# A change to a kernel

A Trainium2 kernel in raw Bass. Each change is traced through the code before it is run; then its result is given, and at the end why.

## The inputs

From the reference program:

~~~python
D_MODEL = 2048
BATCH = 1
SEQ = 256
DEPTH = 2
DEC_BATCH = 8
DEC_SEQ = 1
PAST_LEN = 256
PAGE_SIZE = 128
HS = 64
D_A = D_MODEL // 2
H_A = D_A // HS
R_W = 64
R_A = 64
R_V = 32
GN_EPS = 64e-5
HD = 64
D_B = D_MODEL // 2
H_B = D_B // HD
G_KV = 4
R_Q = H_B // G_KV
KV_W = G_KV * HD
CMP_LEN = 32
CMP_STRIDE = 16
CMP_HID = 128
SEL_LEN = 64
N_TOP = 16
WIN = 512
Q_BLOCK = 32
NUM_BUCKETS = 32
MAX_DIST = 128
SCALE = HD ** -0.5
A_COLS = 4 * D_A + R_W + R_A
B_COLS = 2 * D_B + 6 * KV_W + 3 * H_B
IN_COLS = A_COLS + B_COLS + 2 * D_MODEL
ALPHA = (2 * DEPTH) ** 0.25
BETA = (8 * DEPTH) ** -0.25
LN_EPS = 1e-5
NEG = -1e30
kernel_name = 'hybrid_rwkv7_nsa_decoder_step'
~~~

The reference program's inputs, by name, type and shape:

~~~text
x_prompt: float32 [1, 256, 2048]
x_sample: float32 [8, 1, 2048]
cache_kv: float32 [2, 20, 128, 4, 4, 64]
cache_win_kv: float32 [2, 8, 256, 2, 4, 64]
state_wkv: float32 [2, 8, 16, 64, 64]
state_shift: float32 [2, 8, 4224]
page_table: int32 [8, 2]
w_in: float32 [2, 2048, 11952]
mu_shift: float32 [2, 4224]
rw_w0: float32 [2, 1024]
rw_w2: float32 [2, 64, 1024]
rw_a0: float32 [2, 1024]
rw_a2: float32 [2, 64, 1024]
rw_kk: float32 [2, 1024]
rw_ka: float32 [2, 1024]
rw_rk: float32 [2, 16, 64]
rw_gn_g: float32 [2, 1024]
rw_gn_b: float32 [2, 1024]
rw_v0: float32 [1, 1024]
rw_v1: float32 [1, 1024, 32]
rw_v2: float32 [1, 32, 1024]
cmp_w1: float32 [2, 2, 2048, 128]
cmp_b1: float32 [2, 2, 128]
cmp_w2: float32 [2, 2, 128, 64]
cmp_b2: float32 [2, 2, 64]
rel_bias: float32 [32, 16]
w_up_a: float32 [2, 1024, 2048]
w_up_b: float32 [2, 1024, 2048]
w_out: float32 [2, 2048, 2048]
ln_g: float32 [2, 2048]
ln_b: float32 [2, 2048]
~~~

## The kernel

This version passes the check below. Parts that the changes do not touch are left out, as marked.

~~~python
import math
from contextlib import ExitStack
import numpy as np
import concourse.bass as bass
from concourse import mybir
F32 = mybir.dt.float32
I32 = mybir.dt.int32
ALU = mybir.AluOpType
ACT = mybir.ActivationFunctionType
AX = mybir.AxisListType
P = 128
D = 2048
KT = D // P
SEQ, NB = 256, 8
T = SEQ + NB
DEPTH = 2
HD = 64
NG, NH = 4, 16
R0, K0, V0, LO, Z0 = 0, 8, 16, 24, 25
Q0, KV0, GL, ZB0 = 33, 41, 53, 54
A_TILES = 33
H_TILES = 62
C = 64
NCH = SEQ // C
NPAIR = 8
NQUAD = NPAIR // 2
LEVELS = 5
NBLK = 15
NSQ = NB + 1
CMP_N = 2 * NSQ * 16
UNITS = 8
KEYS = SEQ + 1
A_COLS = 4224
GL_COL = 6784
TAIL_COL = GL_COL + 48
NEG = -1e30
ALPHA = (2 * DEPTH) ** 0.25
LN_EPS, GN_EPS = 1e-5, 64e-5
DECAY = -math.exp(-0.5)
SCALE = HD ** -0.5
MU, PW0, PA0, PKK, PKA, PRK, PGG, PGB, PV0 = 0, 33, 41, 49, 57, 65, 73, 81, 89
LNG, LNB, CB1, B2K = 97, 113, 129, 131
N_PAR = 132
OM, W0H, A0H, V0H, KA1 = 0, 33, 41, 49, 57
N_DER = 66
EPS = 65
HEAD = 12
SPLIT = 12
SPLIT_LAST = 10
IDENT, ONES, BLOCK = 0, 1, 2
N_MATS = 3
SMALL_C = N_MATS * P
STRICT, INCL, LV0, EYE, LV0T = 0, 1, 2, 8, 9
N_SMALL = 10
SCAN_C = SMALL_C + N_SMALL * C
SEL_W = 98 + P
SELT_C = SCAN_C + SEQ + 2 + SEL_W
MASK_C = SELT_C + 2 * P
N_CONST = MASK_C + NB
TILES = ([("lo", LO)] + [("kv", KV0 + i) for i in range(8, 12)] + [("gl", GL)] + [("q", Q0 + i) for i in range(8)]
         + [("zb", ZB0 + i) for i in range(8)] + [("gb", i) for i in range(16)] + [("ga", i) for i in range(8)])
N_TILES = len(TILES)
EARLY = 20
MAIN = ([("v", V0 + i) for i in range(8)] + [("k", K0 + i) for i in range(8)] + [("r", R0 + i) for i in range(8)]
        + [("z", Z0 + i) for i in range(8)] + [("kv", KV0 + i) for i in range(8)])
MAINS = len(MAIN) // 2
K_PAIR, R_PAIR, KV_PAIR = 4, 8, 16
NORM_PAIR = 10
LAST_ODD, EVENS = MAINS - 1 - MAINS % 2, (MAINS + 1) // 2
PAIRED = [("ga", i) for i in range(8, 16)] + [("up", i // 2 + i % 2 * 8) for i in range(16)] + [("out", i) for i in range(16)]
GATES, UPS, PAIRS = 4, 8, 8
OUTS = GATES + UPS
BOTH = OUTS + PAIRS
HALF = T // 2
BLK = KT // 2
QK = BLK // 2
PRODUCTS = 7
UNITS_OF_PAIR = PRODUCTS * BLK
HEAD_AT, HVAR_AT = 28, 48
X_PARTS = [0, 2, 4, 8, 12]
FIRST = {}
for number, (kind, _) in enumerate(TILES):
    FIRST.setdefault(kind, number)
GB_AT = [*range(V0, V0 + 9), KV0 + 6, KV0 + 7, KV0 + 10, KV0 + 11, GL, KV0, KV0 + 1]
BEHIND = {"low": 16, "bon": 4, "a1": 11, "tok": 7}
# ... lines 86 to 89 left out
BEHIND_MIX = {"v0": 4, "v1": 4, "v2": 4, "v3": 4, "vec": 101, "mu": 5, "mu2": 3, "sq": 0, "var": 10, "gbc": 5, "bc2": 5,
# ... lines 91 to 100 left out
    for L in range(DEPTH):
# ... lines 102 to 112 left out
UPTO = plan()
def bucket(d):
    if d < 16:
        return max(d, 0)
    return min(31, 16 + int(math.log(d / 16) / math.log(8) * 16 + 1e-9))
def constants():
# ... lines 119 to 125 left out
    scan = np.tile((np.arange(SEQ) % C != 0)[None], (P, 1))
# ... lines 127 to 133 left out
    def __init__(self, sem, rounds):
        self.sem, self.value, self.passed, self.names = sem, {}, [0], []
        for it, names in enumerate(rounds):
            for name in names.split():
                self.names.append((it, name))
                self.value[it, name] = len(self.names)
            self.passed.append(len(self.names))
        self.k = 0
    def done(self, ins, it, name):
        assert self.names[self.k] == (it, name), ((it, name), self.names[self.k])
        self.k += 1
        ins.then_inc(self.sem, 1)
def hybrid_trunk(nc, ins, outs):
# ... lines 147 to 149 left out
    with ExitStack() as ctx:
        def sb(name, shape, dt=F32):
            return ctx.enter_context(nc.sbuf_tensor(name, shape, dt))
        def sem(name):
            return ctx.enter_context(nc.semaphore(name))
        XT = sb("XT", [P, KT, T])
        H = sb("H", [P, H_TILES, T])
        WT = sb("WT", [P, 2, KT, P])
        CM = sb("CM", [P, N_CONST])
        PICK = sb("PICK", [48, 96])
        TOEP = sb("TOEP", [P, NH, 2 * P])
        BS = sb("BS", [P, KEYS + NBLK])
        PT = sb("PT", [P, DEPTH, N_PAR])
        PD = sb("PD", [P, DEPTH, N_DER])
        SHT = sb("SHT", [P, DEPTH, A_TILES, NB])
        SHO = sb("SHO", [P, A_TILES, NB + 1])
        VF = sb("VF", [P, 8, T])
        VT = sb("VT", [P, 3, 4 * P])
        GT = sb("GT", [P, 2, 48])
        GS = sb("GS", [P, 3, NB])
        KCT = sb("KCT", [P, 2, NSQ * NBLK])
        KNVC = sb("KNVC", [P, NSQ * 4 * HD])
        KN = KNVC[:, 0:8 * T].rearrange("p (t n) -> p t n", n=T)
        VC = KNVC[:, 0:8 * HD].rearrange("p (i n) -> p i n", n=4 * HD)
# ... lines 174 to 177 left out
        PAGES = sb("PAGES", [1, 2 * NB], I32)
        ARENA_N = 11860
        ARENA = sb("ARENA", [P, ARENA_N])
        used = [0]
        def fresh():
            used[0] = 0
        def take(rows, *shape):
            n = int(np.prod(shape))
            a = ARENA[0:rows, used[0]:used[0] + n]
            used[0] += n
            assert used[0] <= ARENA_N, used
            if len(shape) == 2:
                a = a.rearrange("p (a b) -> p a b", b=shape[1])
            if len(shape) == 3:
                a = a.rearrange("p (a b c) -> p a b c", b=shape[1], c=shape[2])
            return a
        PB = ctx.enter_context(nc.psum_tensor("PB", [P, 8, 512], F32))
        def cm(i, n=1):
            return CM[:, i * P:(i + n) * P]
        def small(i, n=1):
            return CM[:, SMALL_C + i * C:SMALL_C + (i + n) * C]
        SCAN = CM[:, SCAN_C:SCAN_C + SEQ]
        ROWOK = CM[:, SCAN_C + SEQ:SCAN_C + SEQ + 1]
        ident = cm(IDENT)
        def to_row(k):
            at = SELT_C - SEL_W + 98 - 2 * (k // 4)
            return slice(32 * (k % 4), 32 * (k % 4) + 32), CM[:, at:at + 32]
        def from_row(k):
            j, v = k % 4, k // 4
            return slice(32 * j, 32 * j + 32), CM[32 * j:32 * j + 32, SELT_C + v * P:SELT_C + v * P + P]
        MASK = CM[:, MASK_C:MASK_C + NB]
        fresh()
        TLO, VV1, SQ = take(P, T), take(P, T), take(P, 8, T)
        RN = take(P, T)
        used[0] -= 9 * T
        AR = take(P, 2 * NCH, 2 * C).rearrange("p q (x n) -> p q x n", x=2)
        BT, KTT, VS, GP = take(P, 2, SEQ), take(P, 2, SEQ), take(P, 2, T), take(P, 2 * NCH, C + 1)
        ST = take(P, 4, C).rearrange("p (i w) n -> p i w n", w=2)
        at_chunks = used[0]
        TH, AV = (take(P, 2 * n, T).rearrange("p (i w) n -> p i w n", w=2) for n in (3, 2))
        LW, CS, GI = take(P, 2, T), take(P, 2, SEQ), take(P, 2, SEQ)
        TMP, BB, KP, RK = (take(P, 2, T) for _ in range(4))
        KF = RK
        used[0] = at_chunks + 6528
        SV = take(P, 6, C)
        YL = [VT[:, j, :].rearrange("p (q n) -> p q n", n=C) for j in range(3)] + [take(P, 2 * NCH, C)]
# ... lines 224 to 226 left out
        XX, YY, LM = take(P, 4 * NCH, C), take(P, 2 * NCH, C), take(P, 2 * NCH, C)
        TOK = take(P, 6, NCH * C).rearrange("p (i w) (c n) -> p i w c n", w=2, n=C)
        LT = take(P, 2 * NCH, C)
        RS, US, STD = take(P, 2, C), take(P, 2, C), take(P, 2, C)
# ... lines 231 to 234 left out
        CTX = take(P, NSQ * 2, 8, NG * 8)
# ... lines 236 to 240 left out
        HX, HY, HT = take(P, 2, 270), take(P, 2, 270), take(P, 2, 270)
        fresh()
        SS = [(take(P, 4, P), take(P, 4, 2 * P)) for _ in range(3)]
        PTS, PCT, VCP = take(P, 2, 2, 3 * P), take(P, NG, SEQ), take(P, 4 * HD)
        SCA = ARENA[:, used[0] - 2816:used[0] - 1792].rearrange("p (g t r n) -> p g t r n", t=2, r=4, n=32)
        NMC, RSC, CGC = (take(P, 2, NG, 4) for _ in range(3))
        NM, RSM, CG = ([take(P, 2, 4) for _ in range(3)] for _ in range(3))
# ... lines 248 to 251 left out
        KTS = [a.rearrange("p (m r t n) -> p m r t n", r=2, t=2, n=KEYS) for a in slots]
        SVS = [a[:, 0:NB // 2 * 1024].rearrange("p (m i n) -> p m i n", i=4, n=256) for a in slots]
        fresh()
        TZB = take(P, 8, T)
        used[0] = slot
        QZ = take(P, NB * 2, 32).rearrange("p (b t) n -> p b t n", t=2)
        SAS, SCS, SNEW = take(P, 2, KEYS), take(P, 16), take(P, 2, NB)
        NMS, RSS, RRS, CGS, GSR = (take(P, 3) for _ in range(5))
        GSM = take(P, 3, NB)
        PTZ = take(P, 4 * NB, 32).rearrange("p (i b) n -> p i b n", b=NB)
        PCZ, PNT, OS = take(P, NB, 32), take(NB, 2, P), take(P, 256)
        assert used[0] <= at_att
        fresh()
        LSQ = H[:, V0:V0 + KT, :]
        LST, LSUM = take(P, T), take(P, T)
        LMA, LDA, LDQ, LVA = (take(P, T) for _ in range(4))
        at_last = used[0]
        take(P, T + 2)
        FT = take(P, 2, T + 2)
# ... lines 271 to 273 left out
        PW = [[block_of(queries, 0), block_of(queries, BLK * P), block_of(KNVC, 0), block_of(KNVC, BLK * P)],
              [WT[:, 0, 0:BLK, :], WT[:, 0, BLK:KT, :], WT[:, 1, 0:BLK, :], WT[:, 1, BLK:KT, :]]]
        spare = flat(H[:, ZB0:ZB0 + 8, :])
        MW = [[block_of(queries, 0), block_of(queries, BLK * P), block_of(spare, 0), block_of(spare, BLK * P)], PW[1]]
        UWA = [queries[:, 0:KT * P].rearrange("p (h n) -> p h n", h=2), WT[:, 0].rearrange("p (h k) n -> p h (k n)", h=2)]
        UWB = [KNVC[:, 0:KT * P].rearrange("p (h n) -> p h n", h=2), WT[:, 1].rearrange("p (h k) n -> p h (k n)", h=2)]
        at_up = ARENA_N - 4 * BLK * HALF
        UT = ARENA[:, at_up:ARENA_N].rearrange("p (i k n) -> p i k n", i=4, n=HALF)
        OT = ARENA[:, at_up - 4 * BLK * HALF:at_up].rearrange("p (i k n) -> p i k n", i=4, n=HALF)
        MT = OT
        assert used[0] <= at_up - 4 * BLK * HALF
        XGS = ARENA[:, at_up:at_up + (KT - 1) * (T + 2)].rearrange("p (k n) -> p k n", n=T + 2)
        XGL = ARENA[:, at_last:at_last + T + 2]
        scaled_x = lambda k, n=T + 2: XGS[:, k, 0:n] if k < KT - 1 else XGL[:, 0:n]
        OS1, OS3, OS2, OS4 = (block_of(flat(TOEP), i * BLK * P) for i in range(4))
        FA, FB = flat(VT)[:, 0:2 * T], flat(VT)[:, 2 * T:4 * T]
        FM = [FA, FB]
        FU = [flat(VT)[:, 4 * T + h * HALF:4 * T + (h + 1) * HALF] for h in range(2)]
# ... lines 292 to 307 left out
        S = {}
        def steps(phase, rounds, **engines):
            for e, names in engines.items():
                S[phase + "_" + e] = Steps(sem(phase + "_" + e), [names(i) if callable(names) else names for i in range(rounds)])
# ... lines 312 to 314 left out
        steps("par", 1, v="om half ka eps")
        steps("low", DEPTH, v=" ".join(f"kk{i}" for i in range(8)) + " max rs kn kn2", a=lambda L: " ".join(f"sq{i}" for i in range(8)) + " lo" + (" vv" if L else "") + " sqrt", t=lambda L: ("vv " if L else "") + "ss bc bc2")
        steps("rw", DEPTH * NQUAD,
              t="low bon a1 tok " + " ".join(f"y{j} z{j}" for j in lv) + " " + " ".join(f"r{c} u{c} s{c} o{c}" for c in ch),
              a="th exp sv lt tok " + " ".join(f"y{j}" + (" tokb" if j == 1 else "") for j in lv) + " " + " ".join(f"r{c} u{c}" for c in ch),
              v=lambda it: ("lw one gate cum kb kf kp rk at rt bt kt " + ("vd vg vm " if it >= NQUAD else "") + "bon g40 g41 x0 x1 x2 lm1 "
                            + " ".join(f"lm{j + 1} z{j}" for j in range(1, LEVELS)) + f" z{LEVELS} st " + " ".join(f"d{c} s{c} o{c}" for c in ch)))
        steps("yl", DEPTH, p="zero")
        steps("mix", DEPTH, a="half tanh gates pick", t="v0 v1 v2 v3 gates pick", v="gl gate")
        steps("mixv", DEPTH, a="v0 v1 v2 v3")
        steps("rs", DEPTH, t="vec y", v="vec " + " ".join(f"m1{h} sa{h} w{h} m2{h} s1{h} m3{h} s2{h} m4{h} y{h}" for h in range(2)) + " y2 out")
        steps("gn", DEPTH, t="mu mu2 var bc bc2", v="yc yc2 eps rs yn yn2 aff bon sz out", a="sq sq2 tanh sqrt")
        steps("cm", DEPTH * 2, a="ctx th", t="h out", v="x0 x x2 x3 x4 g out")
        steps("cb", DEPTH, t="sc pt", v="zero add max sub sum rc cg ok ps", a="exp pt")
        steps("sc", DEPTH * UNITS, t="s0 s1 s", v="add max", a="exp")
        steps("pv", DEPTH * UNITS, t="pt0 pt1 o", v="rc cg ps", a="pt0 pt1")
        steps("po", DEPTH * UNITS, v="o")
# ... lines 332 to 337 left out
        steps("gp", DEPTH * GATES, t="st1 st2 st3 st4p st4", v="f11 v y fin", a="c d u tanh")
        steps("gt", DEPTH, v="t1 t3 t2 t4")
        steps("ut", DEPTH, v="t1a t3a t2a t4a t1b t3b t2b t4b")
        steps("up", DEPTH * UPS, t="st1a st1b st2a st2b st3 p4a st4a p4b st4b", v="f11a f11b va vb ya yb fa fb ga gb sum",
              a="ca cb da db ua ub")
        steps("xa", DEPTH, a="scale")
        steps("xg", DEPTH - 1, a=" ".join(f"x{k}" for k in range(KT)))
        steps("ft", DEPTH - 1, a="t0 t1", v="mean c0 n0 lo whole c1 n1")
        steps("op", DEPTH * PAIRS, t="st1 st2 st3 st4p st4", v="a11 d1 a22 d2 a21 b22 d3")
        steps("os", DEPTH * BOTH, v="s2 s4", p=lambda it: "s1 s3" if it % BOTH else "s3 s1")
        steps("ot", DEPTH, v="t1a t3a t2a t4a t1b t3b t2b t4b t1c t3c t2c t4c t1d t3d t2d t4d")
        sums_and_heads = " ".join(f"sum{i}" for i in range(1, HEAD)) + " hm hc0 sum12 sum13 hc1 hc2 ycb0 ycb1 d e "
        steps("ln", DEPTH, t="head hvar mu var",
              v=lambda L: sums_and_heads + ("yca0 yca1 rs yn0 yn1 yn2 yca2 yn3 yn4 " + " ".join(f"aff{i}" for i in range(SPLIT, KT)) if L + 1 < DEPTH
                                            else "mean yca0 yca1 rs yn0 yn1 yn2 yn4 " + " ".join(f"aff{i}" for i in (*range(12, KT), *range(SPLIT_LAST, 12)))),
              a=lambda L: "hq0 hq1 hq2 hv sq0 sq1 sqrt " + " ".join(f"aff{i}" for i in range(SPLIT if L + 1 < DEPTH else SPLIT_LAST)),
              p=lambda L: "" if L + 1 < DEPTH else "yca1 yca2 yn3")
        parts = [(0, 1), (1, 4), (4, 8), (8, 12), (12, 16)]
        stores = [(0, 3), (3, 6), (6, 8), (12, 16), (8, 10), (10, 12)]
        def step(key, it, name):
            return S[key].sem, S[key].value[it, name]
        def on(eng, key, it, name):
            eng.wait_ge(*step(key, it, name))
        def before(eng, key, it):
            if S[key].passed[it]:
                eng.wait_ge(S[key].sem, S[key].passed[it])
        def mark(key, it, ins, name):
            S[key].done(ins, it, name)
        def parts_of(a, j):
            return a.rearrange("p (b two m) -> p b two m", two=2, m=2 ** j)
        def left(a, j):
            return parts_of(a, j)[:, :, 0, :]
        def right(a, j):
            return parts_of(a, j)[:, :, 1, :]
        def packed_half(a, j):
            return a.rearrange("p (b m) -> p b m", m=2 ** j)
        def projected(eng, L, kind, i=0):
            if kind == "r":
                eng.wait_ge(*step("mm_v", L * MAINS + R_PAIR + i // 2, "mix" + "ab"[i % 2]))
                return
            if kind == "kv" and i < 8:
                eng.wait_ge(*step("mp_a", L * MAINS + KV_PAIR + i // 2, "om"))
                return
            n = L * N_TILES + FIRST[kind] + (i - 8 if kind == "kv" else i)
            eng.wait_ge(tile_out[n % 2], n // 2 + 1)
        def all_projected(eng, L, kind, i):
            n = L * N_TILES + FIRST[kind] + i
            eng.wait_ge(tile_out[n % 2], n // 2 + 1)
            eng.wait_ge(tile_out[1 - n % 2], (n - 1) // 2 + 1)
        def pairs_in_slots(mains, boths):
            return mains * (MAINS // 2) + boths * (BOTH // 2)
        def loads_of_slot(L, i, u):
            return u + 1 + pairs_in_slots(L + (i > 1), L)
        def main_loaded(eng, L, m, b):
            if m % 2:
                before_it = L * N_TILES // 2 + 1 + pairs_in_slots(L, L)
                eng.wait_ge(w_in_slot[b // 2][b % 2], 16 * (before_it + m // 2 + 1))
            else:
                eng.wait_ge(w_in_main[b], 16 * (L * EVENS + m // 2 + 1))
        def pair_step(L, g, name):
            if g < GATES:
                return step("gp_t", L * GATES + g, name)
            if g < OUTS:
                return step("up_t", L * UPS + g - GATES, {"st2": "st2b", "st3": "st3", "st4": "st4b"}[name])
            return step("op_t", L * PAIRS + g - OUTS, name)
        def pair_loaded(eng, L, g, b):
            if g % 2:
                eng.wait_ge(w_in_slot[b // 2][b % 2], 16 * ((L + 1) * N_TILES // 2 + pairs_in_slots(L + 1, L) + g // 2 + 1))
            else:
                eng.wait_ge(w_in_pair[b], 16 * (L * BOTH // 2 + g // 2 + 1))
        def a_tile(L, kind, t):
            return VF[:, t - V0, :] if kind == "v" and L == 0 else H[:, t, :]
        block = ctx.enter_context(nc.Block())
        @block.sync
        def _(sp):
            def load_x(q):
                i, j = X_PARTS[q], (X_PARTS + [KT])[q + 1]
                sp.dma_start(XT[:, i:j, :], x_t[:, i:j, :]).then_inc(d_x[q], 16)
            def load_quarter(q):
                for s in range(2):
                    sp.dma_start(WT[:, s, 4 * q:4 * q + 4, :], w_all[0, s, :, 4 * q:4 * q + 4, :]).then_inc(w_first[s][q], 16)
            def load_block(L, g, b):
                done = w_in_slot[b // 2][b % 2] if g % 2 else w_in_pair[b]
                sp.dma_start(PW[g % 2][b], w_all[L, N_TILES + 2 * MAINS + 2 * g + b // 2, :, BLK * (b % 2):BLK * (b % 2) + BLK, :]).then_inc(done, 16)
            def load_main(L, m, b):
                done = w_in_slot[b // 2][b % 2] if m % 2 else w_in_main[b]
                sp.dma_start(MW[m % 2][b], w_all[L, N_TILES + 2 * m + b // 2, :, BLK * (b % 2):BLK * (b % 2) + BLK, :]).then_inc(done, 16)
# ... lines 425 to 495 left out
            for n in range(2, DEPTH * N_TILES):
# ... lines 497 to 512 left out
                elif i == 2:
                    load_mains(L)
                    sp.wait_ge(*step("mp_t", last, "st1"))
                    sp.wait_ge(*step("ms_p", last, "s3"))
                    sp.wait_ge(*step("ms_v", last, "s4"))
                elif i == 3:
                    sp.wait_ge(*step("mp_t", last, "st4p"))
                elif i > 3:
                    sp.wait_ge(tile_done[s], u)
# ... lines 522 to 524 left out
            for i, j in stores:
                if j <= SPLIT_LAST:
                    sp.wait_ge(*step("ln_a", DEPTH - 1, f"aff{j - 1}"))
                else:
                    sp.wait_ge(*step("ln_v", DEPTH - 1, f"aff{j - 1}"))
                sp.dma_start(y_t[:, i:j, :], XT[:, i:j, :]).then_inc(st_y, 16)
            sp.wait_ge(st_y, 16 * len(stores))
        @block.gpsimd
        def _(po):
            def dma(out, in_, s):
                po.dma_start(out, in_).then_inc(s, 16)
# ... lines 536 to 566 left out
            for L in range(DEPTH):
# ... lines 568 to 592 left out
                def load_pages(kd):
                    for b in range(NB):
                        for pg in range(2):
                            page = po.value_load(PAGES[0:1, b * 2 + pg:b * 2 + pg + 1], min_val=0, max_val=n_phys - 1)
                            dma(CTX[:, 2 * b + pg, :, :], c_cmp[L, page, kd], d_page)
# ... lines 598 to 611 left out
                def load_keys(b):
                    slot = KTS[b % 2][:, b // 2]
                    for pg in range(2):
                        page = po.value_load(PAGES[0:1, b * 2 + pg:b * 2 + pg + 1], min_val=0, max_val=n_phys - 1)
                        dma(slot[:, 0, :, pg * P:pg * P + P], c_sel[L, page, :, 0:2, :], d_att[b % 2])
                    dma(slot[:, 1, :, 0:SEQ], c_win[L, b, :, 0:2, :], d_att[b % 2])
# ... lines 618 to 636 left out
                for g in range(1, BOTH):
# ... lines 638 to 645 left out
                        two = lambda a: a.rearrange("p (h k) n -> p h (k n)", h=2)
                        mark("os_p", L * BOTH + g, add(two(OS1), half(wb, 0), half(wb, 1), ALU.add), "s1")
                        pair_loaded(po, L, g, 0)
                        pair_loaded(po, L, g, 1)
                        mark("os_p", L * BOTH + g, add(two(OS3), half(wa, 0), half(wb, 0), ALU.subtract), "s3")
                    else:
                        mark("os_p", L * BOTH + g, add(OS1, w[2], w[3], ALU.add), "s1")
                        pair_loaded(po, L, g, 0)
                        mark("os_p", L * BOTH + g, add(OS3, w[0], w[2], ALU.subtract), "s3")
            last = DEPTH - 1
            spread = lambda a, n: a.unsqueeze(1).broadcast_to([P, n, T])
            po.wait_ge(*step("ln_v", last, "mean"))
            for i, j, name in ((6, 8, "yca1"), (8, 12, "yca2")):
                mark("ln_p", last, add(XT[:, i:j, :], XT[:, i:j, :], spread(LMA[:, :], j - i), ALU.subtract), name)
            po.wait_ge(*step("ln_p", last, "yca2"))
            po.wait_ge(*step("ln_v", last, "rs"))
            mark("ln_p", last, add(XT[:, 8:12, :], XT[:, 8:12, :], spread(LST[:, :], 4), ALU.mult), "yn3")
            po.wait_ge(st_shift, DEPTH * 16)
            po.wait_ge(st_kv, DEPTH * 16)
            po.wait_ge(st_win, DEPTH * NPAIR * 16)
            po.wait_ge(st_wkv, DEPTH * NPAIR * 16)
            po.wait_ge(st_swkv, DEPTH * 32)
        @block.tensor
        def _(pe):
            mm, tr = nc.tensor.matmul, nc.tensor.transpose
            at = [0]
            def transpose(out, in_):
                return tr(out, in_, ident[0:in_.shape[0], 0:in_.shape[0]])
            def project(*place):
                while at[0] < UPTO[place]:
                    n, k = divmod(at[0], KT)
# ... lines 677 to 693 left out
            def two_tiles():
                for k in range(KT):
                    if k in X_PARTS:
                        pe.wait_ge(d_x[X_PARTS.index(k)], 16)
                    for s in range(2):
                        if k % 4 == 0:
                            pe.wait_ge(w_first[s][k // 4], 16)
                        ins = mm(PB[:, 6 + s, 0:T], WT[:, s, k, :], XT[:, k, :], start=k == 0, stop=k == KT - 1)
                        if k == KT - 1:
                            ins.then_inc(tile_done[s], 1)
                at[0] += 2 * KT
# ... lines 705 to 717 left out
            def main_pair(L, m):
# ... lines 719 to 723 left out
                if m > 1:
                    pe.wait_ge(*step("mp_v", it - 2, "fin"))
                elif m and L:
                    pe.wait_ge(*step("ft_a", L - 1, "t1"))
                main_loaded(pe, L, m, 0)
                for k in range(BLK):
                    if L and m == 0:
                        pe.wait_ge(*step("ln_a", L - 1, f"aff{k}"))
                    mm(a, w[0][:, k, :], XT[:, k, t0], start=k == 0, stop=k == BLK - 1)
                main_loaded(pe, L, m, 1)
                for k in range(BLK):
                    if L and m == 0:
                        pe.wait_ge(*step("ln_a" if BLK + k < SPLIT else "ln_v", L - 1, f"aff{BLK + k}"))
                    ins = mm(b, w[1][:, k, :], XT[:, BLK + k, t0], start=False, stop=k == BLK - 1, skip_group_check=True)
                mark("mp_t", it, ins, "st1")
# ... lines 739 to 904 left out
            def keep_busy(x, bank, n):
                for _ in range(n):
                    mm(PB[:, bank, 0:T], x[:, 0:P], x, start=True, stop=True)
# ... lines 908 to 911 left out
            for L in range(DEPTH):
                if L == 0:
                    two_tiles()
                for m in range(MAINS):
                    main_pair(L, m)
                    if m == NORM_PAIR:
# ... lines 918 to 928 left out
                        mark("low_t", L, ins, "ss")
                pe.wait_ge(*step("low_v", L, "rs"))
                pe.wait_ge(*step("mp_v", L * MAINS + MAINS - 1, "fin"))
                for k in range(6):
# ... lines 933 to 943 left out
                    def wait(*pairs):
                        for key, name in pairs:
                            pe.wait_ge(*step(key, it, name))
# ... lines 947 to 993 left out
                    def beside(j, q, ra):
                        w, c = divmod(q, NCH)
                        k = (2 * w + 1) * NCH + c
                        hm = home(w, ra)
                        if j == 1:
                            return mm(PB[hm, 1 + w, q * C:q * C + C], BT[ra, w, c * C:c * C + C], small(EYE)[ra], start=True, stop=True)
                        weights = {2: G4[hm, k, 0, :], 3: TOK[hm, 0, 1 - w, c, :], 4: TOK[hm, 2, w, c, :]}[j]
                        x = G4[hm, k, 1, :] if j == 3 else TOK[hm, 0, 1 - w, c, :]
                        to, bank = {2: (hm, 1 + w), 3: (hm, 3), 4: (ra, 2 - w)}[j]
                        first = {2: c == 0, 3: q == 0, 4: False}[j]
                        return mm(PB[to, bank, q * C:q * C + C], weights, x, start=first, stop=True, skip_group_check=True)
# ... lines 1005 to 1114 left out
                project(L, "var")
                pe.wait_ge(*step("gn_v", L, "rs"))
                for k in range(6):
                    rows, sel = from_row(k)
                    ins = mm(PB[:, k, 0:T], sel, GNR[rows, :], start=True, stop=True)
                mark("gn_t", L, ins, "bc")
                project(L, "gbc")
                pe.wait_ge(*step("gn_v", L, "yn"))
                for k in range(6, 8):
                    rows, sel = from_row(k)
# ... lines 1125 to 1156 left out
                def half(e):
                    return slice(e * HD, e * HD + HD)
# ... lines 1159 to 1292 left out
                out_pair(L, PAIRS - 2, 0, HEAD_AT)
                pe.wait_ge(*step("ln_v", L, f"sum{HEAD - 1}"))
                mark("ln_t", L, mm(PB[:, 2, 0:T], cm(ONES), LSUM[:, :], start=True, stop=True), "head")
                out_pair(L, PAIRS - 2, HEAD_AT, UNITS_OF_PAIR)
                out_pair(L, PAIRS - 1, 0, HVAR_AT)
                for k in range(HEAD):
                    pe.wait_ge(*step("ln_a", L, f"hq{k // 4}"))
                    rows = slice(32 * (k % 4), 32 * (k % 4) + 32)
                    ins = mm(PB[rows, 3, 0:T], cm(ONES)[:, 0:32], LSQ[:, k, :], start=k < 4, stop=k >= HEAD - 4)
# ... lines 1302 to 1304 left out
                if more:
                    scaled_tile(L + 1, 0, 0, 2)
                pe.wait_ge(*step("ln_a", L, "hv"))
                mm(PB[:, 1, 0:T], cm(ONES), LVA[:, :], start=True, stop=False)
                pe.wait_ge(*step("ln_v", L, f"sum{KT - 3}"))
                mm(PB[:, 0, 0:T], cm(ONES), LSUM[:, :], start=True, stop=False)
                pe.wait_ge(*step("op_v", (L + 1) * PAIRS - 1, "d3"))
# ... lines 1312 to 1317 left out
                for k in range(HEAD, KT):
                    pe.wait_ge(*step("ln_a", L, f"sq{(k - HEAD) // 2}"))
                    mm(PB[:, 1, 0:T], cm(ONES), LSQ[:, k, :], start=False, stop=False)
                pe.wait_ge(*step("ln_v", L, "e"))
                mark("ln_t", L, mm(PB[:, 1, 0:T], ident, LDQ[:, :], start=False, stop=True), "var")
                if more:
# ... lines 1324 to 1326 left out
        def _(sc):
            act = nc.scalar.activation
            at = [0]
            def copy(out, in_):
                return act(out, in_, ACT.Copy)
            def square(L, i):
                sc.wait_ge(*step("mm_v", L * MAINS + K_PAIR + i // 2, "mix" + "ab"[i % 2]))
                mark("low_a", L, act(SQ[:, i, :], H[:, K0 + i, :], ACT.Square, scale=PT[:, L, PKK + i:PKK + i + 1]), f"sq{i}")
# ... lines 1335 to 1360 left out
            for L in range(DEPTH):
# ... lines 1362 to 1402 left out
                    def wait(*pairs):
                        for key, name in pairs:
                            sc.wait_ge(*step(key, it, name))
# ... lines 1406 to 1470 left out
                def stage_rows(kd):
                    for g in range(NG):
                        tile = H[(g % 2) * HD:(g % 2) * HD + HD, KV0 + 2 * kd + g // 2, 0:SEQ].rearrange(
                            "p (a i j two) -> p two a j i", two=2, j=8, i=8)
                        for par in range(2):
                            ins = copy(CTX[par * HD:par * HD + HD, 2 * NB:2 * NSQ, :, 8 * g:8 * g + 8], tile[:, par])
                    mark("cm_a", L * 2 + kd, ins, "ctx")
# ... lines 1478 to 1519 left out
                def exponentials(u):
                    it = L * UNITS + u
                    sc.wait_ge(*step("sc_v", it, "max"))
                    for t in range(2):
                        for i in range(4):
                            x = SS[u % 3][t][:, i, :]
                            ins = act(x, x, ACT.Exp, bias=NM[u % 3][:, t, i:i + 1], accum_out=RSM[u % 3][:, t, i:i + 1])
                    mark("sc_a", it, ins, "exp")
# ... lines 1528 to 1535 left out
                for u in range(UNITS):
# ... lines 1537 to 1541 left out
                    for e in range(2):
                        sc.wait_ge(*step("pv_t", it, f"pt{e}"))
                        if e == 0 and u:
                            sc.wait_ge(*step("pv_t", it - 1, "o"))
                        mark("pv_a", it, copy(PTS[:, e], PB[:, 3:5, 0:3 * P]), f"pt{e}")
                        take_out(L, f"pt{e}{u}")
                    take_out(L, f"o{u}")
                def load_window_values(odd):
                    sc.wait_ge(*step("as_t", L, f"sc{odd}"))
                    for m in range(NB // 2):
                        sc.dma_start(SVS[odd][:, m, 2:4, :], c_win[L, 2 * m + odd, :, 2:4, :]).then_inc(d_win[odd], 16)
# ... lines 1553 to 1610 left out
                def scaled_pair(j):
                    if L + 1 == DEPTH:
                        return
                    sc.wait_ge(*step("op_v", L * PAIRS + j, "d3"))
                    if j == 0:
                        for i, col in enumerate((LNG, LNB)):
                            copy(XGS[:, :, T + i], PT[:, L, col:col + KT - 1])
                            copy(XGL[:, T + i:T + i + 1], PT[:, L, col + KT - 1:col + KT])
                    for k in (2 * j, 2 * j + 1):
                        mark("xg_a", L, act(scaled_x(k, T), XT[:, k, :], ACT.Copy, scale=PT[:, L, LNG + k:LNG + k + 1]), f"x{k}")
                for j in range(PAIRS - 2):
                    scaled_pair(j)
                for q in range(3):
                    if q == 1:
                        scaled_pair(PAIRS - 2)
                    sc.wait_ge(*step("ln_v", L, f"hc{q}"))
                    x = LSQ[:, 4 * q:4 * q + 4, :]
                    mark("ln_a", L, act(x, x, ACT.Square), f"hq{q}")
                sc.wait_ge(*step("ln_t", L, "hvar"))
                mark("ln_a", L, act(LVA[:, :], PB[:, 3, 0:T], ACT.Copy, scale=1.0 / 32), "hv")
                scaled_pair(PAIRS - 1)
                for q in range(2):
                    i = HEAD + 2 * q
                    sc.wait_ge(*step("ln_v", L, f"ycb{q}"))
                    mark("ln_a", L, act(LSQ[:, i:i + 2, :], XT[:, i:i + 2, :], ACT.Square), f"sq{q}")
                sc.wait_ge(*step("ln_t", L, "var"))
                mark("ln_a", L, act(LST[:, :], PB[:, 1, 0:T], ACT.Sqrt, bias=PD[:, L, EPS:EPS + 1], scale=1.0 / D), "sqrt")
                more = L + 1 < DEPTH
                split = SPLIT if more else SPLIT_LAST
                for q, (i, j) in enumerate(parts):
                    if i < split:
                        sc.wait_ge(*step("ln_v" if more or q < 3 else "ln_p", L, f"yn{q}"))
                    for t in range(i, min(j, split)):
                        mark("ln_a", L, act(XT[:, t, :], XT[:, t, :], ACT.Identity, scale=PT[:, L, LNG + t:LNG + t + 1],
                                            bias=PT[:, L, LNB + t:LNB + t + 1]), f"aff{t}")
        @block.vector
        def _(ve):
            tt, ts, stt = nc.vector.tensor_tensor, nc.vector.tensor_scalar, nc.vector.scalar_tensor_tensor
            cp, red, recip = nc.vector.tensor_copy, nc.vector.tensor_reduce, nc.vector.reciprocal
            at, mixed = [0], [0]
            def spread(a, *shape):
                return a.broadcast_to(list(shape))
            def mix(*place):
                while (at[0] + 1) * KT <= UPTO[place]:
                    n = at[0]
# ... lines 1656 to 1658 left out
                    at[0] += 1
                    if kind != "lo" or L:
                        continue
                    mixed[0] += 1
# ... lines 1663 to 1668 left out
            def first_tile(L, s):
                def v(name, ins):
                    mark("ft_v", L - 1, ins, name)
                    ve.wait_ge(*step("ft_v", L - 1, name))
# ... lines 1673 to 1677 left out
                v(f"c{s}", stt(y, LMA[:, :], gain, y, ALU.mult, ALU.add))
                v(f"n{s}", tt(y, y, LST[:, :], ALU.mult))
                if kind == "kv":
                    ts(H[:, t, :], y, shift, None, ALU.add).then_inc(tile_out[s], 1)
# ... lines 1682 to 1688 left out
            def main_mix(L, m):
                f = FM[m % 2]
                ve.wait_ge(*step("mp_a", L * MAINS + m, "om"))
                for i in range(2):
                    kind, t = MAIN[2 * m + i]
                    x = f[:, i * T:i * T + T]
                    mu = PT[:, L, MU + t:MU + t + 1]
                    dest = a_tile(L, kind, t)
                    cp(SHO[:, t, :], x[:, SEQ - 1:T])
                    stt(dest[:, 1:SEQ], x[:, 0:SEQ - 1], mu, dest[:, 1:SEQ], ALU.mult, ALU.add)
                    mark("mm_v", L * MAINS + m, stt(dest[:, SEQ:T], SHT[:, L, t, :], mu, dest[:, SEQ:T], ALU.mult, ALU.add), "mix" + "ab"[i])
# ... lines 1700 to 1712 left out
            def main_tokens(L):
                low, high = XT[:, 0:BLK, :], XT[:, BLK:KT, :]
                t1, t2, t3, t4 = (MT[:, x] for x in range(4))
                mark("mt_v", L, tt(t1, low[:, :, HALF:T], low[:, :, 0:HALF], ALU.subtract), "t1")
                mark("mt_v", L, tt(t3, high[:, :, HALF:T], low[:, :, HALF:T], ALU.subtract), "t3")
                ve.wait_ge(*step("mt_v", L, "t1"))
                mark("mt_v", L, tt(t2, high[:, :, HALF:T], t1, ALU.subtract), "t2")
                ve.wait_ge(*step("mt_v", L, "t2"))
                mark("mt_v", L, tt(t4, high[:, :, 0:HALF], t2, ALU.subtract), "t4")
            def main_pairs(L):
                for m in range(MAINS):
# ... lines 1724 to 1730 left out
                    if m == NORM_PAIR + 3:
                        ve.wait_ge(*step("low_a", L, "sqrt"))
                        mark("low_v", L, recip(RN[:, :], RN[:, :]), "rs")
                    if 0 < m <= KV_PAIR:
                        main_mix(L, m - 1)
                    ve.wait_ge(*step("mp_a", it, "d"))
                    mark("mp_v", it, tt(f[:, T + HALF:2 * T], f[:, T + HALF:2 * T], second[:, HALF:T], ALU.add), "v")
                    if L and m < 2:
                        first_tile(L, m)
                    if K_PAIR < m <= R_PAIR:
                        ve.wait_ge(*step("mm_v", it - 1, "mixb"))
                        if m == K_PAIR + 1 and L:
                            ve.wait_ge(*step("as_t", L - 1, "o"))
                        for k in range(2 * (m - 1 - K_PAIR), 2 * (m - K_PAIR)):
# ... lines 1745 to 1749 left out
                    mark("mp_v", it, tt(f[:, HALF:HALF + T].rearrange("p (a n) -> p a n", n=HALF),
                                        second[:, 0:T].rearrange("p (a n) -> p a n", n=HALF),
                                        spread(FU[m % 2].unsqueeze(1), P, 2, HALF), ALU.add), "fin")
                    if m + 1 < MAINS:
                        main_sums(L, m + 1)
# ... lines 1755 to 1761 left out
            for L in range(DEPTH):
                def own(key, name):
                    ve.wait_ge(*step(key, L, name))
                if L:
                    ve.wait_ge(st_shift, 16 * L)
                if L:
                    ve.wait_ge(*step("ln_a", L - 1, f"aff{SPLIT - 1}"))
                    ve.wait_ge(*step("ln_v", L - 1, f"aff{KT - 1}"))
                else:
                    for q in range(len(X_PARTS)):
# ... lines 1772 to 1785 left out
                    def wait(*names):
                        for n in names:
                            key, name = n if isinstance(n, tuple) else ("rw_v", n)
                            ve.wait_ge(*step(key, it, name))
                    def v(name, ins):
                        mark("rw_v", it, ins, name)
                    def par(col, w):
                        return PT[:, L, col + hp + w:col + hp + w + 1]
# ... lines 1794 to 1974 left out
                    def wait2(*pairs):
                        for key, name in pairs:
                            ve.wait_ge(*step(key, ik, name))
# ... lines 1978 to 2055 left out
                def taken(u):
                    it = L * UNITS + u
                    ve.wait_ge(*step("pv_t", it, "o"))
                    mark("po_v", it, cp(H[:, Q0 + u, 0:SEQ], PB[:, 5, (u % 2) * 256:(u % 2) * 256 + 256]), "o")
# ... lines 2060 to 2135 left out
                def fourth_sum(g):
                    ve.wait_ge(*step("os_v", L * BOTH + g, "s2"))
                    pair_loaded(ve, L, g, 1)
                    if g:
                        ve.wait_ge(*pair_step(L, g - 1, "st4"))
                    if GATES <= g < OUTS:
                        ins = tt(halves(OS4), UWA[g % 2][:, :, QK * P:BLK * P], halves(OS2), ALU.subtract)
                    else:
                        ins = tt(OS4, PW[g % 2][1], OS2, ALU.subtract)
                    mark("os_v", L * BOTH + g, ins, "s4")
# ... lines 2146 to 2155 left out
                def up_tokens(h):
                    name = "ab"[h]
                    own("gn_v" if h == 0 else "zb_v", "out")
                    base = (Z0, ZB0)[h]
                    low, high = H[:, base:base + QK, :], H[:, base + QK:base + BLK, :]
                    t1, t2, t3, t4 = (UT[:, x, QK * h:QK * h + QK, :] for x in range(4))
                    mark("ut_v", L, tt(t1, low[:, :, HALF:T], low[:, :, 0:HALF], ALU.subtract), "t1" + name)
                    mark("ut_v", L, tt(t3, high[:, :, HALF:T], low[:, :, HALF:T], ALU.subtract), "t3" + name)
                    own("ut_v", "t1" + name)
                    mark("ut_v", L, tt(t2, high[:, :, HALF:T], t1, ALU.subtract), "t2" + name)
                    own("ut_v", "t2" + name)
                    mark("ut_v", L, tt(t4, high[:, :, 0:HALF], t2, ALU.subtract), "t4" + name)
# ... lines 2168 to 2181 left out
                for g in range(GATES):
# ... lines 2183 to 2194 left out
                    mark("gp_v", it, tt(f[:, HALF:HALF + T].rearrange("p (a n) -> p a n", n=HALF),
                                        second[:, 0:T].rearrange("p (a n) -> p a n", n=HALF),
                                        spread(FU[g % 2].unsqueeze(1), P, 2, HALF), ALU.add), "fin")
                    second_sum(g + 1)
                    fourth_sum(g + 1)
                for g in range(UPS):
# ... lines 2201 to 2203 left out
                    for h in range(2):
                        ve.wait_ge(*step("up_a", it, "c" + "ab"[h]))
                        mark("up_v", it, tt(f[h][:, 0:HALF], f[h][:, 0:HALF], first[h][:, HALF:T], ALU.add), "f11" + "ab"[h])
                    if g and g % 2 == 0:
                        out_tokens(g // 2 - 1)
                    for h in range(2):
# ... lines 2210 to 2215 left out
                    for h in range(2):
                        name = "ab"[h]
                        ve.wait_ge(*step("up_t", it, "st4" + name))
                        mark("up_v", it, tt(f[h][:, HALF:HALF + T].rearrange("p (a n) -> p a n", n=HALF),
                                            second[h][:, 0:T].rearrange("p (a n) -> p a n", n=HALF),
                                            spread(FU[h].unsqueeze(1), P, 2, HALF), ALU.add), "f" + name)
                        if g + 1 == UPS:
                            continue
# ... lines 2224 to 2242 left out
                for j in range(PAIRS):
# ... lines 2244 to 2247 left out
                    def centre_head(q):
                        mark("ln_v", L, tt(LSQ[:, 4 * q:4 * q + 4, :], XT[:, 4 * q:4 * q + 4, :], spread(LMA[:, :].unsqueeze(1), P, 4, T),
                                           ALU.subtract), f"hc{q}")
                    ve.wait_ge(*step("op_t", it, "st1"))
# ... lines 2252 to 2254 left out
                    for t in (2 * j - 2, 2 * j - 1):
                        if t > 0:
                            if t == 1:
                                ve.wait_ge(*step("op_v", it - 1, "d3"))
                            elif t > 2 or j > 1:
                                own("ln_v", f"sum{t - 1}")
                            if t == HEAD:
                                own("ln_t", "head")
                            mark("ln_v", L, tt(LSUM[:, :], XT[:, 0, :] if t == 1 else LSUM[:, :], XT[:, t, :], ALU.add), f"sum{t}")
                    if j == PAIRS - 1:
                        centre_head(1)
# ... lines 2266 to 2269 left out
                    if j == PAIRS - 2:
                        own("ln_t", "head")
                        mark("ln_v", L, ts(LMA[:, :], PB[:, 2, 0:T], 1.0 / (HEAD * P), None, ALU.mult), "hm")
                        own("ln_v", "hm")
                        centre_head(0)
                    if j == PAIRS - 1:
# ... lines 2276 to 2281 left out
                    mark("op_v", it, tt(x12_21.rearrange("p (a n) -> p a n", n=HALF), x12_21.rearrange("p (a n) -> p a n", n=HALF),
                                        spread(first[:, 0:HALF].unsqueeze(1), P, 2, HALF), ALU.add), "d3")
                    if j + 1 < PAIRS:
                        second_sum(OUTS + j + 1)
# ... lines 2286 to 2288 left out
                def centred(i, n, name):
                    x = XT[:, i:i + n, :]
                    mark("ln_v", L, stt(x, spread(PB[:, 0:1, 0:T], P, n, T), -1.0 / D, x, ALU.mult, ALU.add), name)
                for q in range(2):
                    if L + 1 < DEPTH:
                        ve.wait_ge(*step("xg_a", L, f"x{HEAD + 2 * q + 1}"))
                    centred(HEAD + 2 * q, 2, f"ycb{q}")
                mark("ln_v", L, stt(LDA[:, :], PB[:, 0, 0:T], -1.0 / D, LMA[:, :], ALU.mult, ALU.add), "d")
                own("ln_v", "d")
                mark("ln_v", L, stt(LDQ[:, :], LDA[:, :], HEAD * P, LDA[:, :], ALU.mult, ALU.mult), "e")
                more = L + 1 < DEPTH
                if more:
                    for q in range(2):
                        centred(4 * q, 4, f"yca{q}")
                else:
                    own("ln_v", "e")
                    mark("ln_v", L, ts(LMA[:, :], PB[:, 0, 0:T], 1.0 / D, None, ALU.mult), "mean")
                    centred(0, 4, "yca0")
                    centred(4, 2, "yca1")
                own("ln_a", "sqrt")
                mark("ln_v", L, recip(LST[:, :], LST[:, :]), "rs")
                own("ln_v", "rs")
                for q, (i, j) in enumerate(parts):
                    x = XT[:, i:j, :]
                    if q == 2 and not more:
                        own("ln_p", "yca1")
                    if q == 3:
                        if not more:
                            continue
                        centred(8, 4, "yca2")
                        own("ln_v", "yca2")
                    mark("ln_v", L, tt(x, x, spread(LST[:, :].unsqueeze(1), P, j - i, T), ALU.mult), f"yn{q}")
                own("ln_v", "yn4")
                for t in range(SPLIT, KT) if more else (*range(12, KT), *range(SPLIT_LAST, 12)):
                    if not more and t == SPLIT_LAST:
                        own("ln_p", "yn3")
                    mark("ln_v", L, ts(XT[:, t, :], XT[:, t, :], PT[:, L, LNG + t:LNG + t + 1], PT[:, L, LNB + t:LNB + t + 1],
                                       ALU.mult, ALU.add), f"aff{t}")
def packed(i):
    c, f = np.ascontiguousarray, np.float32
    out = {}
    x = np.concatenate([i["x_prompt"].reshape(SEQ, D), i["x_sample"].reshape(NB, D)], 0)
    out["x_t"] = c(x.T.reshape(KT, P, T).transpose(1, 0, 2))
    w = np.zeros((DEPTH, N_TILES + len(MAIN) + len(PAIRED), P, KT, P), f)
    w_in = i["w_in"].reshape(DEPTH, KT, P, -1)
    heads = lambda a: a.reshape(*a.shape[:-1], 2, 2, 4, HD).swapaxes(-3, -2).reshape(a.shape)
    w_q, w_zb = heads(w_in[..., Q0 * P:Q0 * P + 8 * P]), heads(w_in[..., TAIL_COL:TAIL_COL + 8 * P])
# ... lines 2336 to 2365 left out
    out["v2w"] = c(np.tile(i["rw_v2"][0], (4, 1)))
# ... lines 2367 to 2375 left out
    out["bs"] = c(np.tile(i["rel_bias"][np.array(far)].T, (NB, 1)))
# ... lines 2377 to 2415 left out
OUTPUTS = [(P, KT, T), (DEPTH, P, 12, T), (DEPTH, NB, P, 4, 256), (DEPTH, NPAIR, P, C), (DEPTH, P, A_TILES, NB + 1),
           (DEPTH, P, C, C)]
def kernel(**inputs):
# ... lines 2419 to 2423 left out
    for name, a in packed({k: _np.asarray(v) for k, v in inputs.items()}).items():
        arrays[f"in_{name}"] = a
        ins.append(nc.dram_tensor(f"in_{name}", a.shape, mybir.dt.from_np(a.dtype), kind="ExternalInput").ap())
    for i, shape in enumerate(OUTPUTS):
        outs.append(nc.dram_tensor(f"out_{i}", shape, F32, kind="ExternalOutput").ap())
# ... lines 2429 to 2432 left out
~~~

## The check

Each version is built for the chip and then run in the instruction-level simulator with its race detector on. The run must end, and the outputs must be finite and agree with the reference within bounds. A version can fail by a data race, a semaphore race, a deadlock, NaN or inf, wrong values, a read of memory that it has not written, or a refusal by the build. The simulator fills memory that was never written with NaN and refuses most reads of bytes that still belong to an earlier tile.

## Change 1, to the kernel above

~~~diff
--- before.py
+++ after.py
@@ -350,7 +350,7 @@
         steps("ln", DEPTH, t="head hvar mu var",
               v=lambda L: sums_and_heads + ("yca0 yca1 rs yn0 yn1 yn2 yca2 yn3 yn4 " + " ".join(f"aff{i}" for i in range(SPLIT, KT)) if L + 1 < DEPTH
                                             else "mean yca0 yca1 rs yn0 yn1 yn2 yn4 " + " ".join(f"aff{i}" for i in (*range(12, KT), *range(SPLIT_LAST, 12)))),
-              a=lambda L: "hq0 hq1 hq2 hv sq0 sq1 sqrt " + " ".join(f"aff{i}" for i in range(SPLIT if L + 1 < DEPTH else SPLIT_LAST)),
+              a=lambda L: "hq0 hq1 hq2 hv sq0 sq1 sqrt " + ("" if L + 1 < DEPTH else "rs ") + " ".join(f"aff{i}" for i in range(SPLIT if L + 1 < DEPTH else SPLIT_LAST)),
               p=lambda L: "" if L + 1 < DEPTH else "yca1 yca2 yn3")
         parts = [(0, 1), (1, 4), (4, 8), (8, 12), (12, 16)]
         stores = [(0, 3), (3, 6), (6, 8), (12, 16), (8, 10), (10, 12)]
@@ -658,7 +658,7 @@
             for i, j, name in ((6, 8, "yca1"), (8, 12, "yca2")):
                 mark("ln_p", last, add(XT[:, i:j, :], XT[:, i:j, :], spread(LMA[:, :], j - i), ALU.subtract), name)
             po.wait_ge(*step("ln_p", last, "yca2"))
-            po.wait_ge(*step("ln_v", last, "rs"))
+            po.wait_ge(*step("ln_a", last, "rs"))
             mark("ln_p", last, add(XT[:, 8:12, :], XT[:, 8:12, :], spread(LST[:, :], 4), ALU.mult), "yn3")
             po.wait_ge(st_shift, DEPTH * 16)
             po.wait_ge(st_kv, DEPTH * 16)
@@ -1637,6 +1637,9 @@
                 mark("ln_a", L, act(LST[:, :], PB[:, 1, 0:T], ACT.Sqrt, bias=PD[:, L, EPS:EPS + 1], scale=1.0 / D), "sqrt")
                 more = L + 1 < DEPTH
                 split = SPLIT if more else SPLIT_LAST
+                if not more:
+                    sc.wait_ge(*step("ln_v", L, "rs"))
+                    mark("ln_a", L, copy(LST[:, :], PB[:, 2, 0:T]), "rs")
                 for q, (i, j) in enumerate(parts):
                     if i < split:
                         sc.wait_ge(*step("ln_v" if more or q < 3 else "ln_p", L, f"yn{q}"))
@@ -2306,7 +2309,8 @@
                     centred(0, 4, "yca0")
                     centred(4, 2, "yca1")
                 own("ln_a", "sqrt")
-                mark("ln_v", L, recip(LST[:, :], LST[:, :]), "rs")
+                root = LST[:, :] if more else PB[:, 2, 0:T]
+                mark("ln_v", L, recip(root, LST[:, :]), "rs")
                 own("ln_v", "rs")
                 for q, (i, j) in enumerate(parts):
                     x = XT[:, i:j, :]
@@ -2317,7 +2321,7 @@
                             continue
                         centred(8, 4, "yca2")
                         own("ln_v", "yca2")
-                    mark("ln_v", L, tt(x, x, spread(LST[:, :].unsqueeze(1), P, j - i, T), ALU.mult), f"yn{q}")
+                    mark("ln_v", L, tt(x, x, spread(root.unsqueeze(1), P, j - i, T), ALU.mult), f"yn{q}")
                 own("ln_v", "yn4")
                 for t in range(SPLIT, KT) if more else (*range(12, KT), *range(SPLIT_LAST, 12)):
                     if not more and t == SPLIT_LAST:
~~~

### Trace

1. Hunks.
- H1: `ln_a` step list gains `rs` after `sqrt`, for the last layer (L=1) only.
- H2: GpSimd's wait before `yn3` moves from `ln_v rs` to `ln_a rs`.
- H3: ScalarE, last layer: waits `ln_v rs`, copies `PB[:, 2, 0:T]` to `LST`, marks `ln_a rs`.
- H4: VectorE `recip` writes `root`, which is `PB[:, 2, 0:T]` when L=1 and `LST` when L=0.
- H5: VectorE `yn{q}` multiplies read `root` broadcast.

2. H1, counts. Layer 0 `ln_a`: hq0..hq2, hv, sq0, sq1, sqrt = 7, aff0..11 = 12, total 19. Layer 1: sqrt = 26, rs = 27, aff0..aff9 = 28..37. ScalarE marks sqrt, rs, then aff0, which matches the assert in `done`. The stores wait by name (`step("ln_a", DEPTH - 1, f"aff{j - 1}")`), so their values shift with the list. For L=0, `root` is `LST` and the code is unchanged.

3. Deadlock? `ln_v rs` needs `own("ln_a", "sqrt")`, which is marked before the new ScalarE wait. The copy then runs, GpSimd gets 27 and marks `yn3`. ScalarE's q=0..2 wait on `ln_v yn0..yn2`; q=3 has i=8 < 10 and waits `ln_p yn3`, after the copy in program order. VectorE's `yn2` needs `ln_p yca1`, which comes before GpSimd's new wait. The chain has no cycle.

4. H4, legality. `recip` writes 264 fp32 = 1056 bytes into bank 2, a 4-byte dtype inside the 2 KiB bank. In H5 `tt` has one SBUF input and one PSUM input, the most the Trainium skill's page "PSUM — Partial Sum Buffer" allows VectorE. The broadcast has the shape (P, j-i, T), as the AP is 2-D like `LST[:, :]`. GpSimd still reads only `LST` in SBUF.

5. H4, earlier users of bank 2. `head` (matmul into `PB[:, 2, 0:T]`) precedes `var` on TensorE, and that PSUM page states matmuls complete in program order. `sqrt` waits `ln_t var`, and `recip` waits `sqrt`. So every matmul up to `var` is complete before `recip`. The VectorE read `hm` is followed by `own("ln_v", "hm")`. After `var` TensorE work sits under `if more`, so none is printed for L=1. `out_pair` and its bank choices are left out. On the printed lines the write is ordered.

6. H3, `LST` hazards. The copy overwrites `LST`. The previous reader is `recip`, covered by `sc.wait_ge(*step("ln_v", L, "rs"))`. The previous writer is `sqrt`, covered through VectorE's wait on it. For L=1 VectorE reads `LST` no more after `rs`. GpSimd reads it only after `ln_a` reaches 27. The value is the same reciprocal, copied in fp32, so values are unaffected.

7. H3 against H5: who touches bank 2 after `rs`? Both engines are released by the same increment.
- ScalarE: `sc.wait_ge(*step("ln_v", L, "rs"))`, then `copy(LST[:, :], PB[:, 2, 0:T])` reads bank 2 on all 128 partitions.
- VectorE: `own("ln_v", "rs")`, then the loop over `parts`.
 - q=0, `XT[:, 0:1]`: reads bank 2 with no further wait.
 - q=1, `XT[:, 1:4]`: no wait.
 - q=2, `XT[:, 4:8]`: waits `own("ln_p", "yca1")`. GpSimd marks that before its wait on `ln_a rs`, so it says nothing of the copy.
 - q=3: skipped by `continue`.
 - q=4, `XT[:, 12:16]`: no wait.

Is there a wait on `ln_a rs` in VectorE? The only one added is on GpSimd. VectorE's first indirect order after the copy is `own("ln_p", "yn3")` at t = 10, after yn4. In the other direction, ScalarE waits `yn0` only after the copy. So the ScalarE read and the four VectorE reads of bank 2, in all four quadrants, are unordered, and yn0 starts together with the copy.

8. Do two reads count? The same PSUM page says two engines on one bank × quadrant at once raise `PSUM_COLLISION`, reads against reads included. It reports ScalarE-read with VectorE-read colliding on 20 of 20 executes, with wrong data returned. Nothing in this raw kernel inserts an order.

9. Weighing. Counts, liveness, operand legality and `LST` ordering close in steps 2 to 6. The fault in steps 7 and 8 is present on every schedule, because no semaphore relates the copy to yn0, yn1, yn2 or yn4. It comes at the end of layer 1, with no earlier fault found. The Trainium skill does not say whether the race detector reports read against read on a bank, which leaves some chance of a pass. The expected first failure is a PSUM bank conflict on bank 2 between ScalarE's `rs` copy and VectorE's `yn0`.

Verdict before the run: it fails with a data race (chance of passing: 20 in 100).

### Result

The version failed with a data race.

~~~text
PsumBankConflict: PSUM bank conflict (core 0): Activation READ(PB) and the earlier DVE READ(PB) both use PSUM bank 2, partitions 0-31, and nothing orders them: the earlier instruction is DVE instruction #1879 and engine Activation is only synchronized with DVE instructions through #1875.
Prior Instruction I-21999 : DVE TensorTensor out=[dt.float32@XT_set+3168:[[4224, 128], [1, 1056]]] in=[dt.float32@XT_set+3168:[[4224, 128], [1, 1056]], dt.float32@PB_set+1024:[[4096, 128], [0, 4], [1, 264]]] op=AluOpType.mult  update:S[ln_v]++1
Current Instruction I-18248 : ACT Activation wait:S[ln_v]>=59 out=[dt.float32@ARENA_set:[[11860, 128], [1, 264]]] in=[dt.float32@PB_set+1024:[[4096, 128], [1, 264]], 0, 1, 0] func=ActivationFunctionType.Copy  update:S[ln_a]++1
~~~

## Trying a fix

Step 7 found this fault. Activation's `rs` copy waits `S[ln_v]>=59`, the `recip` (#1875); DVE #1879, offset 3168 = 12 × 264, is `yn4`. A repair must order the copy against every `yn`: VectorE waits for `ln_a rs` before the loop.

~~~diff
--- before.py
+++ after.py
@@ -2313,4 +2313,6 @@
                 mark("ln_v", L, recip(root, LST[:, :]), "rs")
                 own("ln_v", "rs")
+                if not more:
+                    own("ln_a", "rs")
                 for q, (i, j) in enumerate(parts):
                     x = XT[:, i:j, :]
~~~

In the last layer `yn0`, `yn1`, `yn2` and `yn4` now start after the copy has completed, so the two engines' reads of bank 2 are ordered. No step is added, so no count moves. The copy waits only for `ln_v rs`, marked before the new wait, so no cycle arises. What remains is a second conflict on bank 2 with left-out TensorE work, which step 5 makes unlikely. Chance of passing: 93 in 100.

The patched version passed the check.

The run confirms that `own("ln_a", "rs")` removes the conflict and adds no deadlock; the patched version was not run on a chip. The patch cures the fault: the copy finishes before VectorE's reads of bank 2 start. "every `yn`" is too wide: in the last layer GpSimd runs `yn3` on `LST`, and `po.wait_ge(*step("ln_a", last, "rs"))` already ordered it.

## Why change 1 failed

The rule comes from the Trainium skill's page "PSUM — Partial Sum Buffer": two engines on one bank × quadrant must be ordered, reads against reads included. A run on a chip would raise `PSUM_COLLISION` when the reads overlap in time, and colliding reads mostly return wrong data. Before the change `recip` wrote `LST` in SBUF, and VectorE and GpSimd read it there, so no PSUM bank was shared by these reads.

The trace in hindsight. Step 7 decided it: it listed `yn0`, `yn1`, `yn2` and `yn4` as bank-2 reads unordered against the copy, and step 8 supplied the read-against-read rule. Step 9 named another partner, "between ScalarE's `rs` copy and VectorE's `yn0`"; the reported instruction is `yn4`. The `ln_a` counts of step 2 (19, 26, 27, 28..37) recount correctly. The result settles the doubt in step 9: the detector reports read against read on a bank. Step 5 rested partly on left-out lines, since the banks that `out_pair` uses are not printed; the patched version passed with no conflict there.

To carry over. When a raw Bass change moves data into PSUM, list every engine that touches that bank and find a semaphore path between each pair of accesses from different engines that share a quadrant of it, two reads included. An increment that releases two engines does not order them against each other.
